# A change to a kernel

A Trainium2 kernel in raw Bass. Each change is traced through the code before it is run; then its result is given, and at the end why.

## The inputs

From the reference program:

~~~python
D_MODEL = 1024
BATCH = 1
SEQ = 256
DEPTH = 1
DEC_BATCH = 8
DEC_SEQ = 4
PAST_LEN = 1024
PAGE_SIZE = 128
CONV_CH = D_MODEL // 2
CONV_K = 3
N_HEADS = 8
N_KV_HEADS = 2
GROUP = N_HEADS // N_KV_HEADS
HEAD_DIM = 64
CMP_STRIDE = 16
CMP_LEN = 2 * CMP_STRIDE
CMP_HIDDEN = 2 * HEAD_DIM
SEL_BLOCK = 64
SEL_TOPN = 16
WINDOW = 512
BAND_BLOCK = 128
Q_BLOCK = 128
ROPE_THETA = 10000.0
PEER_HEADS = 8
PEER_NKEYS = 128
PEER_EXPERTS = PEER_NKEYS * PEER_NKEYS
PEER_QDIM = 256
PEER_HALF = PEER_QDIM // 2
PEER_TOPK = 16
PEER_BLOCK = 128
RMS_EPS = 1e-6
NEG = -1e30
FORCE_BONUS = 1e4
Q_W = N_HEADS * HEAD_DIM
KV_W = N_KV_HEADS * HEAD_DIM
IN_SIZES = (CONV_CH, CONV_CH, CONV_CH, Q_W, KV_W, KV_W, KV_W, KV_W, KV_W, KV_W, 3 * N_HEADS, 2 * D_MODEL)
IN_WIDTH = sum(IN_SIZES)
kernel_name = 'hybrid_shortconv_nsa_peer_step'
~~~

The reference program's inputs, by name, type and shape:

~~~text
x_prompt: float32 [1, 256, 1024]
x_sample: float32 [8, 4, 1024]
cache_cmp_k: float32 [1, 80, 128, 2, 64]
cache_cmp_v: float32 [1, 80, 128, 2, 64]
cache_slc_k: float32 [1, 80, 128, 2, 64]
cache_slc_v: float32 [1, 80, 128, 2, 64]
cache_win_k: float32 [1, 8, 512, 2, 64]
cache_win_v: float32 [1, 8, 512, 2, 64]
state_conv: float32 [1, 8, 2, 512]
page_table: int32 [8, 8]
norm_mix: float32 [1, 1024]
w_in: float32 [1, 1024, 4888]
conv_w: float32 [1, 3, 512]
cmp_pos_k: float32 [1, 32, 64]
cmp_w1_k: float32 [1, 32, 64, 128]
cmp_b1_k: float32 [1, 128]
cmp_w2_k: float32 [1, 128, 64]
cmp_pos_v: float32 [1, 32, 64]
cmp_w1_v: float32 [1, 32, 64, 128]
cmp_b1_v: float32 [1, 128]
cmp_w2_v: float32 [1, 128, 64]
q_norm: float32 [1, 64]
k_norm_cmp: float32 [1, 64]
k_norm_slc: float32 [1, 64]
k_norm_win: float32 [1, 64]
w_out_conv: float32 [1, 512, 1024]
w_out_nsa: float32 [1, 512, 1024]
w_o: float32 [1, 1024, 1024]
norm_ffn: float32 [1, 1024]
peer_wq: float32 [1, 1024, 2048]
peer_sub_keys: float32 [1, 8, 2, 128, 128]
peer_u: float32 [1, 16384, 1024]
peer_v: float32 [1, 16384, 1024]
~~~

## The kernel

This version passes the check below. Parts that the changes do not touch are left out, as marked.

~~~python
from contextlib import ExitStack
import numpy as np
import concourse.bass as bass
from concourse import mybir
D = 1024
SEQ = 256
NB = 8
NQ = 4
PAST = 1024
PAGE = 128
NPOOL = 80
NH, NG, R = 8, 2, 4
HD = 64
# ... lines 14 to 20 left out
P = 128
NS = NB * NQ
NT = SEQ + NS
# ... lines 24 to 27 left out
PAGES = PAST // PAGE
SETB = 4
# ... lines 30 to 45 left out
W_TOK, W_CONV, W_MG, W_YC, W_YN, W_O, W_Q, W_U, W_V, W_END = 0, 12, 24, 40, 44, 48, 56, 72, 200, 328
# ... lines 47 to 52 left out
CONST, NCONST = columns([("iota", P), ("ident", P), ("ones", P), ("cos", 3 * HD), ("sin", 3 * HD), ("causal", 2 * P),
                         ("cmpmask", 32), ("newmask", 2 * NS), ("winmask", NQ), ("ov", NSEL), ("forced", NSEL),
                         ("jp1", NSEL), ("rep", 2 * P), ("gsel", NH), ("iota16", PTOP)])
SMALL, NSMALL = columns([("norm_mix", KC), ("norm_ffn", KC), ("conv_w", 12), ("b1", 2), ("pos", 32),
                         ("state", 4 * NB * 2), ("gain", 12 * HD), ("kcgain", HD), ("w2", 2 * HD)])
ARENA = PK * NT
# ... lines 59 to 65 stand in the diff
                    ("tv", 3 * 128), ("ti", 128), ("ab", 256), ("abf", 256), ("gi", 9 * P), ("z8", 48), ("rr", 2 * NT)])
RT["cand"], RT["eq"] = (0, 2048), (2048, 4096)
assert USED <= HALF * NT, USED
# ... lines 69 to 76 stand in the diff
    return min(max(w_group(j) + 1, 0), GROUPS) * GRP
Q_TILES, U_TILES = 16, PK
POOL_LOW = (Q_TILES + 2, Q_TILES + ROUTE_AT + 2)
# ... lines 80 to 88 left out
def program(nc, A, O):
    with ExitStack() as ctx:
        def sb(name, shape, dt=F32):
            return ctx.enter_context(nc.sbuf_tensor(name, shape, dt))
        def sem(name):
            return ctx.enter_context(nc.semaphore(name))
        ps = ctx.enter_context(nc.psum_tensor("ps", [P, 8, 512], F32))
        with nc.sbuf_tensor("aux", [P, AUX], F32) as aux:
            pass
# ... lines 98 to 102 left out
        h2_hi = sb("h2_hi", [P, KC, NT], F32R)
        mov_hi.append(h2_hi[:, 0:2, :].rearrange("p k n -> p (k n)"))
        mov_lo.append(h2_hi[:, 2:4, :].rearrange("p k n -> p (k n)"))
# ... lines 106 to 111 stand in the diff
        ptab = sb("ptab", [1, 64], I32)
        oh = aux[:, HOT:HOT + 2 * GRP * 2 * P].rearrange("p (i x o c) -> p i x o c", i=2, x=GRP, o=2)
        with nc.sbuf_tensor("arena", [P, ARENA], F32) as arena:
            pass
# ... lines 116 to 122 left out
        bias = aux[:, STATS + 102 + 9 * NH:STATS + 104 + 9 * NH]
# ... lines 124 to 126 left out
        def M(name):
            a, b = SMALL[name]
            return sml[:, a:b]
        def ar(name, lo=0, n=None):
            a, b = AR[name]
            return arena[:, a + lo:(b if n is None else a + lo + n)]
# ... lines 133 to 140 left out
        ident = C("ident")
        rr = ar("rr").rearrange("p (i n) -> p i n", i=2)
        rr2 = rt("rr").rearrange("p (i n) -> p i n", i=2)
        hg = arena[:, 0:KC * NT].rearrange("p (k n) -> p k n", k=KC)
        rows = arena[:, :].rearrange("p (j n) -> p j n", n=NT)
        ptok = ar("b", 0, 3 * QKV).rearrange("p (t c) -> p t c", t=3)
        qn = ar("b", 3 * QKV, 768)
        qr = ar("b", 3 * QKV + 768, 768)
        tmpq = ar("b", 3 * QKV + 1536, 768)
        xsq = ar("b", 0, KC * NT).rearrange("p (k n) -> p k n", k=KC)
        xsq2 = ar("vset", 0, KC * NT).rearrange("p (k n) -> p k n", k=KC)
# ... lines 152 to 161 stand in the diff
        qbn = ar("qbn").rearrange("p (b m) -> p b m", b=NB)
        qbr = ar("qbr").rearrange("p (b m) -> p b m", b=NB)
        ksT, kwT = ar("ksT"), ar("kwT")
        zT = ar("z").rearrange("p (k n) -> p k n", k=4)
        oT = ar("oT").rearrange("p (r n) -> p r n", r=R)
        up = ar("up").rearrange("p (k n) -> p k n", k=4)
        us = ar("us").rearrange("p (k b n) -> p k b n", k=4, b=NB)
        vnew = ar("vnew").rearrange("p (t c) -> p t c", t=3)
        kcT = ar("kcT")
        vc = ar("vc").rearrange("p (b c) -> p b c", c=P)
        sec, hid = ar("sec"), ar("hid")
        kcn = ar("kcn").rearrange("p (t c) -> p t c", c=P)
# ... lines 174 to 177 left out
        S = Sems()
        def low_done(eng, e):
            eng.wait_ge(S["w_low_pool" if on_pool(e) else "w_low"], low_count(e))
        ring_in = [sem(f"ring_in{i}") for i in range(RING)]
        def link_on(eng, s):
            count = [0]
            def link(ins):
                count[0] += 1
                ins.then_inc(s, 1)
# ... lines 187 to 201 stand in the diff
            elif b == 2:
                eng.wait_ge(S["kcn_turned"], 5)
                eng.wait_ge(S["comp_out"], 10)
            elif b:
                eng.wait_ge(S["p_scored"], 4)
            if h == 2:
                eng.dma_start(kplaces[b % 4][2], A["cache_win_kT"][b]).then_inc(S[f"k_in{b % 4}_2"], 16)
                return
            for p in range(4):
                at = b * PAGES + 4 * h + p
                page = eng.value_load(ptab[0:1, at:at + 1], min_val=0, max_val=NPOOL - 1)
                eng.dma_start(kplaces[b % 4][h][:, p * P:(p + 1) * P], A["cache_slc_k"][bass.ds(page, 1)].rearrange("o p c -> (o p) c"))\
# ... lines 214 to 217 left out
        def slot_ready(eng, i):
            eng.wait_ge(ring_in[i % RING], 16 * (i // RING + 1))
        @block.sync
        def _(sp):
            for i in range(4):
                sp.dma_start(xT[:, 2 * i:2 * i + 2, :], A["xT"][:, 2 * i:2 * i + 2, :]).then_inc(S[f"x_in{i}"], 16)
            def load(i):
# ... lines 225 to 228 left out
                if i < W_CONV:
                    w = PIECES[i // 4][1]
                    sp.dma_start(ring[:, i % RING, 0:2 * w], A[f"wtok{i // 4}"][i % 4]).then_inc(ring_in[i % RING], 16)
                    return
                src = A["wT"][i - W_CONV] if i < W_YC else A["wout"][i - W_YC]
                sp.dma_start(ring[:, i % RING, :], src).then_inc(ring_in[i % RING], 16)
            for i in range(W_CONV):
                load(i)
                if i == RING - 1:
                    sp.dma_start(ar("a", 0, 4096), A["w1"]).then_inc(S["w1_in"], 16)
# ... lines 239 to 243 left out
            for i in range(W_CONV, W_U):
# ... lines 245 to 256 left out
                if i == W_YN - 1:
                    sp.dma_start(xT[:, :, :], A["xT"]).then_inc(S["x_again"], 16)
# ... lines 259 to 261 left out
                if i == W_Q - 1:
                    sp.dma_start(rt("sub"), A["sub"]).then_inc(S["sub_in"], 16)
            for j in range(PK):
                low_done(sp, W_U + j - RING - W_Q)
                sp.dma_start(ring[:, j % RING, :], A["uT"][j]).then_inc(ring_in[j % RING], 16)
            for t in range(PK):
                low_done(sp, W_V + t - RING - W_Q)
                sp.dma_start(ring[:, t % RING, :], A["v"][v_tile(t)]).then_inc(ring_in[t % RING], 16)
# ... lines 270 to 277 left out
        def _(pool):
            pool.memset(ar("qbn"), 0.0).then_inc(S["zeroed"], 1)
            pool.memset(ar("qbr"), 0.0).then_inc(S["zeroed"], 1)
            pool.memset(up[:, :, 0:2], 0.0).then_inc(S["zeroed"], 1)
            pool.memset(hid[:, :], 0.0).then_inc(S["zeroed"], 1)
            pool.dma_start(ptab[:, :], A["pages"]).then_inc(S["ptab_in"], 16)
            pool.wait_ge(S["ptab_in"], 16)
            def load_values(s):
                for b4 in range(SETB):
                    b = SETB * s + b4
                    for p in range(PAGES):
                        page = pool.value_load(ptab[0:1, b * PAGES + p:b * PAGES + p + 1], min_val=0, max_val=NPOOL - 1)
                        pool.dma_start(vset[s][:, (b4 * 8 + p) * P:(b4 * 8 + p + 1) * P],
                                       A["cache_slc_v"][bass.ds(page, 1)].rearrange("o p c -> (o p) c")).then_inc(S[f"v_in{s}"], 16)
                    pool.dma_start(vset[s][:, 4096 + b4 * 512:4096 + (b4 + 1) * 512].rearrange("p (t c) -> p t c", t=4),
                                   A["cache_win_v"][b].rearrange("(t p) c -> p t c", p=P)).then_inc(S[f"v_in{s}"], 16)
# ... lines 294 to 301 left out
            pool.wait_ge(S["comp_mm"], 10)
# ... lines 303 to 312 left out
        def _(act):
            act.dma_start(cst[:, :], A["consts"]).then_inc(S["consts_in"], 16)
            act.dma_start(sml[:, :], A["smalls"]).then_inc(S["smalls_in"], 16)
# ... lines 316 to 319 left out
            act.activation(rr[:, 1, :], rr[:, 0, :], ACT.Sqrt).then_inc(S["x_std"], 1)
            act.wait_ge(S["ptab_in"], 16)
            load_chunks(act, 2)
            for p, (c0, w) in enumerate(PIECES):
                act.wait_ge(S["slots_used"], 4 * (p + 1))
                for t, (n0, n) in enumerate(TILES):
                    act.activation(ptok[0:n, t, c0:c0 + w], ps[0:n, 3 * (p % 2) + t, 0:w], ACT.Copy).then_inc(S["tok_copied"], 1)
            def copy_cc(c):
# ... lines 328 to 330 left out
                act.activation(rr[:, 1, :], ps[:, 5, 0:NT], ACT.Copy).then_inc(S["cc_copied"], 1)
            for t, (n0, n) in enumerate(TILES):
# ... lines 333 to 335 left out
                for name, c in (("kc", C_KC), ("vc", C_VC)):
                    act.dma_start(O[name][n0:n0 + n, :], ptok[0:n, t, c:c + P]).then_inc(S["kv_rows_out"], 16)
                act.dma_start(O["vs"][n0:n0 + n, :], ptok[0:n, t, C_VS:C_VS + P]).then_inc(S["rows_out"], 16)
                copy_cc(t)
                act.wait_ge(S["qk_ready"], t + 1)
                act.dma_start(O["ks"][n0:n0 + n, :], qr[0:n, 512:640]).then_inc(S["k_rows_out"], 16)
                for v, src in enumerate([qr[0:n, 640:768], ptok[0:n, t, C_VS + P:C_VS + 2 * P]]):
                    done = S[["k_rows_out", "rows_out"][v]]
                    if t < 2:
                        act.dma_start(O[["kw", "vw"][v]][n0:n0 + n, :], src).then_inc(done, 16)
                    else:
                        act.dma_start(O[["wk", "wv"][v]][:, WINDOW - NQ:WINDOW, :], src).then_inc(done, 16)
                act.wait_ge(S["qk_turned"], t + 1)
                if t < 2:
                    act.activation(qnT[:, :, n0:n0 + n], ps[:, 0, :].rearrange("p (r n) -> p r n", r=R), ACT.Copy)
                    act.activation(qrT[:, :, n0:n0 + n], ps[:, 1, :].rearrange("p (r n) -> p r n", r=R), ACT.Copy)
# ... lines 352 to 358 stand in the diff
                    act.wait_ge(S["zeroed"], 4)
                    for i, q in enumerate((qbn, qbr)):
                        for g in range(NG):
                            for r in range(R):
                                act.activation(
                                    q[64 * g:64 * g + 64, :, 16 * g:16 * g + 16].rearrange("p b (q r) -> p b q r", r=R)[:, :, :, r],
                                    ps[64 * g:64 * g + 64, i, r * P:r * P + NS].rearrange("p (b q) -> p b q", b=NB), ACT.Copy)
                act.activation(ksT[:, n0:n0 + n], ps[:, 2, 0:n], ACT.Copy)
                act.activation(kwT[:, n0:n0 + n], ps[:, 2, P:P + n], ACT.Copy).then_inc(S["qT_copied"], 1)
# ... lines 368 to 370 left out
            act.wait_ge(S["u_ready"], 4)
            cstate = O["cstate"].rearrange("p (k n) -> p k n", k=4)
# ... lines 373 to 381 stand in the diff
                    act.wait_ge(S["kcn_var"], 1)
# ... lines 383 to 393 stand in the diff
                act.wait_ge(S["comp_out"], u + 1)
                if v == 0:
                    act.activation(kcn[0:n, t, :], ps[0:n, 5, 0:P], ACT.Copy).then_inc(S["cmp_copied"], 1)
                elif t < 4:
                    act.activation(vc[0:64, 2 * t:2 * t + 2, :], ps[0:64, 5, 0:256].rearrange("p (b c) -> p b c", b=2), ACT.Copy)\
                        .then_inc(S["cmp_copied"], 1)
                else:
                    act.activation(vc[0:16, 8, :], ps[0:16, 5, 0:P], ACT.Copy).then_inc(S["cmp_copied"], 1)
                if u == 7:
                    for t in range(5):
# ... lines 404 to 409 stand in the diff
                for c in range(4):
                    i = 4 * u + c
                    act.wait_ge(S["slots_used"], W_MG + i + 1)
                    act.activation(mg[:, i, :], ps[:, 6 + i % 2, 0:NT], ACT.Exp, scale=-1.0).then_inc(S["mg_exp"], 1)
                    if c == 0:
# ... lines 415 to 417 left out
                        for i8 in range(8):
                            last = act.activation(sc[:, i8 * nk:(i8 + 1) * nk], sc[:, i8 * nk:(i8 + 1) * nk], ACT.Exp,
                                                  bias=st[:, i8:i8 + 1], accum_out=st[:, 16 + i8:17 + i8])
# ... lines 421 to 423 left out
                act.activation(pT[:, 0:w // 2], ps[:, 0:2, :].rearrange("p b c -> p (b c)")[:, 0:w // 2], ACT.Copy)
                act.activation(pT[0:16, 2048:2560], ps[0:16, 4, :], ACT.Copy).then_inc(S["pT_act"], 1)
                act.wait_ge(S["po_mm"], u + 1)
                act.activation(oT[64 * g:64 * g + 64, :, qt * P:(qt + 1) * P],
                               ps[64 * g:64 * g + 64, 5, :].rearrange("p (r n) -> p r n", r=R), ACT.Copy).then_inc(S["po_copied"], 1)
            def sample_exps(s):
                act.wait_ge(S["sc_max"], s + 1)
                act.activation(sc[:, 1600:1663], sc[:, 1600:1663], ACT.Exp, bias=st[:, 2:3], accum_out=st[:, 10:11]).then_inc(S["sc_exp"], 1)
                act.wait_ge(S["ss_max"], s + 1)
                act.activation(sc[:, 0:1056], sc[:, 0:1056], ACT.Exp, bias=st[:, 0:1], accum_out=st[:, 8:9])
                act.activation(sc[:, 1056:1600], sc[:, 1056:1600], ACT.Exp, bias=st[:, 1:2], accum_out=st[:, 9:10]).then_inc(S["ss_exp"], 1)
# ... lines 435 to 453 stand in the diff
                if e >= 2:
                    act.wait_ge(S["hi_used"], e - 1)
                    low_done(act, e - 2)
                act.activation(w_hi[e % 2][:, :], ring[:, (W_Q + e) % RING, :], ACT.Copy).then_inc(S["w_high"], 1)
            for k in range(KC):
# ... lines 459 to 461 left out
                act.activation(hg_hi[:, k, :], hg[:, k, :], ACT.Copy).then_inc(S["hg_high"], 1)
# ... lines 463 to 468 left out
            for i in range(Q_TILES):
                w_high(i + 2)
                if i < KC:
                    act.wait_ge(S["h2_ready"], i + 1)
                    act.activation(h2_hi[:, i, :], hg[:, i, :], ACT.Copy).then_inc(S["h2_high"], 1)
            for t, (n0, n) in enumerate(TILES):
# ... lines 475 to 477 left out
                act.activation(rt("sp")[:, t * 2048:t * 2048 + w], ps[:, b0:b0 + 4, :].rearrange("p b c -> p (b c)")[:, 0:w], ACT.Copy)\
# ... lines 479 to 498 left out
            def mov_high(pp):
# ... lines 500 to 502 left out
                act.activation(mov_hi[pp % 2][:, :], arena[:, 2 * pp * NT:(2 * pp + 2) * NT], ACT.Copy).then_inc(S["mov_high"], 1)
# ... lines 504 to 527 left out
        def _(dve):
            link = link_on(dve, S["dve_order"])
            def mean_square(rr):
                dve.tensor_scalar(rr[:, 0, :], ps[:, 0, 0:NT], 1.0 / D, EPS, ALU.mult, ALU.add).then_inc(S["x_var"], 1)
            def scaled(out, k, gain, rr):
                return dve.scalar_tensor_tensor(out=out[:, k, :], in0=xT[:, k, :], scalar=gain[:, k:k + 1], in1=rr[:, 0, :],
# ... lines 534 to 537 left out
            mean_square(rr)
            dve.wait_ge(S["x_std"], 1)
            link(dve.reciprocal(rr[:, 0, :], rr[:, 1, :]))
# ... lines 541 to 546 stand in the diff
                dve.wait_ge(S["tok_copied"], 3 + t + 1)
                if t:
                    dve.wait_ge(S["qk_turned"], t)
                    dve.wait_ge(S["k_rows_out"], 32 * t)
                qk = ptok[0:n, t, 0:768]
                link(dve.tensor_tensor(tmpq[0:n, :], qk, qk, ALU.mult))
                link(dve.tensor_reduce(st[0:n, 0:12], heads(tmpq[0:n, :]), AX.X, ALU.add))
                dve.tensor_scalar(st[0:n, 0:12], st[0:n, 0:12], 1.0 / HD, EPS, ALU.mult, ALU.add).then_inc(S["qk_var"], 1)
# ... lines 555 to 557 left out
                link(dve.tensor_tensor(qn[0:n, :], qn[0:n, :], M("gain")[0:n, :], ALU.mult))
# ... lines 559 to 563 left out
                dve.tensor_tensor(qr[0:n, :], qr[0:n, :], tmpq[0:n, :], ALU.add).then_inc(S["qk_ready"], 1)
            cw = M("conv_w").rearrange("p (k c) -> p k c", k=3)
            def conv(c):
                dve.wait_ge(S["cc_copied"], c + 1)
                dve.wait_ge(S["slots_used"], W_CONV + 3 * c + 2)
                dve.tensor_tensor(up[:, c, 2:258], ps[:, 6, 0:SEQ], rr[:, 1, 0:SEQ], ALU.mult)
                dve.tensor_tensor(us[:, c, :, 2:6], ps[:, 6, SEQ:NT].rearrange("p (b n) -> p b n", b=NB),
                                  rr[:, 1, SEQ:NT].rearrange("p (b n) -> p b n", b=NB), ALU.mult).then_inc(S["u_ready"], 1)
                dve.wait_ge(S["u_ready"], c + 1)
                z_p, z_s = zT[:, c, 0:SEQ], zT[:, c, SEQ:NT].rearrange("p (b n) -> p b n", b=NB)
                dve.tensor_scalar(z_p, up[:, c, 0:SEQ], cw[:, 0, c:c + 1], None, ALU.mult)
                link(dve.tensor_scalar(z_s, us[:, c, :, 0:4], cw[:, 0, c:c + 1], None, ALU.mult))
                for k in (1, 2):
                    dve.scalar_tensor_tensor(out=z_p, in0=up[:, c, k:k + SEQ], scalar=cw[:, k, c:c + 1], in1=z_p, op0=ALU.mult, op1=ALU.add)
                    link(dve.scalar_tensor_tensor(out=z_s, in0=us[:, c, :, k:k + 4], scalar=cw[:, k, c:c + 1], in1=z_s, op0=ALU.mult, op1=ALU.add))
                dve.wait_ge(S["slots_used"], W_CONV + 3 * c + 3)
                dve.tensor_tensor(zT[:, c, :], ps[:, 7, 0:NT], zT[:, c, :], ALU.mult).then_inc(S["z_ready"], 1)
# ... lines 581 to 585 left out
            for t, (n0, n) in enumerate(TILES):
                dve.tensor_copy(vnew[0:n, t, :], ptok[0:n, t, C_VS:C_VS + 2 * P]).then_inc(S["vnew_ready"], 1)
            dve.wait_ge(S["gate_exp"], 3)
# ... lines 589 to 602 stand in the diff
                    continue
                dve.wait_ge(S["cmp_copied"], 5)
                k2 = kcn.rearrange("p t (g d) -> p (t g) d", d=HD)
                sq = ar("b", 0, 5 * P).rearrange("p (g d) -> p g d", d=HD)
                for n, lo, hi in ((P, 0, 8), (16, 8, 10)):
# ... lines 608 to 610 left out
                    link(dve.tensor_reduce(st[0:n, lo:hi], sq[0:n, lo:hi], AX.X, ALU.add))
                dve.tensor_scalar(st[:, 0:10], st[:, 0:10], 1.0 / HD, EPS, ALU.mult, ALU.add).then_inc(S["kcn_var"], 1)
                dve.wait_ge(S["kcn_std"], 1)
                link(dve.reciprocal(st[:, 0:10], st[:, 16:26]))
                for n, lo, hi in ((P, 0, 8), (16, 8, 10)):
                    link(dve.tensor_tensor(k2[0:n, lo:hi], k2[0:n, lo:hi], over(st[0:n, lo:hi], 2, HD), ALU.mult))
                    dve.tensor_tensor(k2[0:n, lo:hi], k2[0:n, lo:hi], over(M("kcgain")[0:n, :], 1, hi - lo), ALU.mult).then_inc(S["kcn_ready"], 1)
            for u in range(4):
# ... lines 619 to 623 left out
                cs = st[:, 32:96].rearrange("p (r c) -> p r c", r=R)
                link(dve.scalar_tensor_tensor(out=cs, in0=ps[:, 4, 0:64].rearrange("p (r c) -> p r c", r=R), scalar=SCALE,
                                              in1=over(C("cmpmask")[:, 16 * qt:16 * qt + 16], 1, R), op0=ALU.mult, op1=ALU.add))
# ... lines 627 to 649 left out
                dve.tensor_copy(pT[:, w // 2:w], ps[:, 0:4, :].rearrange("p b c -> p (b c)")[:, w // 2:w]).then_inc(S["pT_dve"], 1)
# ... lines 651 to 655 left out
            for s in range(2):
# ... lines 657 to 659 left out
                dve.tensor_reduce(rg[:, 3 * s:3 * s + 3], t24.rearrange("p e b -> p b e"), AX.X, ALU.add).then_inc(S["rg_ready"], 1)
# ... lines 661 to 666 left out
            def gate_conv(chunks):
                for m in chunks:
                    y_product(W_YC, m)
                    dve.tensor_tensor(mg[:, m, :], ps[:, 4 + m % 2, 0:NT], mg[:, m, :], ALU.mult).then_inc(S["yc_used"], 1)
            for s in range(2):
# ... lines 672 to 677 left out
                nm = C("newmask")[:, NS * s:NS * s + NS]
                dve.scalar_tensor_tensor(out=sc[:, 1024:1056], in0=ps[:, 3, 0:32], scalar=SCALE, in1=nm, op0=ALU.mult, op1=ALU.add)
                dve.scalar_tensor_tensor(out=sc[:, 1568:1600], in0=ps[:, 3, 32:64], scalar=SCALE, in1=nm, op0=ALU.mult, op1=ALU.add)
                link(dve.tensor_scalar(sc[:, 1056:1568], ps[:, 2, :], SCALE, None, ALU.mult))
                link(dve.tensor_tensor(sc[:, 1056:1060], sc[:, 1056:1060], C("winmask"), ALU.add))
                link(dve.tensor_reduce(st[:, 1:2], sc[:, 1056:1600], AX.X, ALU.max, negate=True))
                dve.wait_ge(S["sc_exp"], s + 1)
                link(dve.reciprocal(st[:, 10:11], st[:, 10:11]))
                dve.tensor_scalar(cn, cn, st[:, 10:11], None, ALU.mult).then_inc(S["cn_ready"], 1)
                dve.wait_ge(S["cn_turned"], s + 1)
# ... lines 688 to 695 stand in the diff
                link(dve.tensor_reduce(st[:, 12:13], blk, AX.X, ALU.min))
                link(dve.scalar_tensor_tensor(out=eq, in0=blk, scalar=st[:, 12:13], in1=C("jp1"), op0=ALU.is_equal, op1=ALU.mult))
                link(dve.tensor_reduce(st[:, 13:14], eq, AX.X, ALU.max))
                link(dve.tensor_scalar(eq, C("jp1"), st[:, 13:14], NEG, ALU.is_equal, ALU.mult))
                link(dve.scalar_tensor_tensor(out=sc[:, 0:1024].rearrange("p (j c) -> p j c", c=BLK),
                                              in0=ps[:, 0:2, :].rearrange("p b c -> p (b c)").rearrange("p (j c) -> p j c", c=BLK),
                                              scalar=SCALE, in1=over(eq[:, 0:16], 2, BLK), op0=ALU.mult, op1=ALU.add))
                dve.tensor_reduce(st[:, 0:1], sc[:, 0:1056], AX.X, ALU.max, negate=True).then_inc(S["ss_max"], 1)
                dve.wait_ge(S["ss_exp"], s + 1)
                link(dve.reciprocal(st[:, 8:10], st[:, 8:10]))
                link(dve.tensor_tensor(st[:, 8:10], st[:, 8:10], rg[:, 3 * s + 1:3 * s + 3], ALU.mult))
# ... lines 707 to 720 stand in the diff
                    dve.wait_ge(S["merged"], m)
                link(dve.tensor_tensor(mt, ps[:, 4 + m % 2, 0:NT], mg[:, 8 + m, :], ALU.mult))
                dve.tensor_tensor(mg[:, m, :], mg[:, m, :], mt, ALU.add).then_inc(S["merged"], 1)
# ... lines 724 to 730 left out
            for m in range(KC):
                dve.wait_ge(S["slots_used"], W_O + m + 1)
                dve.tensor_tensor(xT[:, m, :], xT[:, m, :], ps[:, 2 + m % 2, 0:NT], ALU.add).then_inc(S["x1_ready"], 1)
                dve.wait_ge(S["x1_ready"], m + 1)
                dve.tensor_scalar(hg[:, m, :], xT[:, m, :], M("norm_ffn")[:, m:m + 1], None, ALU.mult).then_inc(S["hg_ready"], 1)
# ... lines 736 to 851 left out
            for dh in range(2):
                dve.wait_ge(S["lo_used"], Q_TILES + U_TILES + PK - 1 + dh)
                for m in range(4):
                    x = xT[:, 4 * dh + m, :]
                    dve.tensor_tensor(x, x, ps[:, VBANK[dh][m], 0:NT], ALU.add).then_inc(S["y_ready"], 1)
        @block.tensor
        def _(pe):
# ... lines 859 to 884 left out
            def conv_chunks(c):
# ... lines 886 to 890 left out
                if c:
                    pe.wait_ge(S["u_ready"], c)
                project(W_CONV + 3 * c + 1, 6, xT).then_inc(S["slots_used"], 1)
                if c:
                    pe.wait_ge(S["z_ready"], c)
# ... lines 896 to 921 stand in the diff
                else:
                    pe.wait_ge(S["qT_copied"], t)
                for i, q in enumerate((qn, qr)):
                    for r in range(R):
                        pe.transpose(ps[:, i, r * P:r * P + n], q[0:n, r * P:(r + 1) * P], ident[0:n, 0:n])
                if t < 2:
                    for v, c in enumerate((C_KC, C_VC)):
                        pe.transpose(ps[:, 2, (2 + v) * P:(3 + v) * P], ptok[:, t, c:c + P], ident)
# ... lines 930 to 941 stand in the diff
                pe.wait_ge(S["hid_ready"], u + 1)
                if u:
                    pe.wait_ge(S["cmp_copied"], u)
                w2 = M("w2")[:, v * HD:(v + 1) * HD]
                if v == 0 or t == 4:
                    for g in range(NG):
                        last = pe.matmul(ps[0:n, 5, g * HD:(g + 1) * HD], hid[:, g * n:(g + 1) * n], w2, start=True, stop=True)
                else:
                    for b in range(2):
                        for g in range(NG):
# ... lines 952 to 961 stand in the diff
                if u == 8:
                    for t in range(5):
                        n = P if t < 4 else 16
                        pe.wait_ge(S["kcn_ready"], 1 if t < 4 else 2)
                        if t >= 2:
                            pe.wait_ge(S["kcT_copied"], t - 1)
                        pe.transpose(ps[:, 6 + t % 2, 0:n], kcn[0:n, t, :], ident[0:n, 0:n]).then_inc(S["kcn_turned"], 1)
            pe.wait_ge(S["kcT_copied"], 5)
            pe.wait_ge(S["cmp_copied"], 10)
            pe.wait_ge(S["vnew_ready"], 3)
            for u in range(4):
                qt, g = u // 2, u % 2
# ... lines 974 to 979 left out
                for r in range(R):
                    pe.matmul(ps[:, 4, 16 * r:16 * r + 16], qnT[lane, r, n0:n0 + P], kcT[lane, 4 * P:4 * P + 16], start=True, stop=True)
# ... lines 982 to 990 left out
                for i in range(8):
                    for kt in range(qt + 1):
                        x = i * (qt + 1) + kt
                        pe.transpose(flat[:, x * P:(x + 1) * P], sc[:, x * P:(x + 1) * P], ident)
                for r in range(R):
# ... lines 996 to 1015 left out
            def score(s):
                if s:
                    pe.wait_ge(S["spT_act"], s)
                    pe.wait_ge(S["spT_dve"], s)
                for b4 in range(SETB):
                    b = SETB * s + b4
                    rows = slice(32 * b4, 32 * b4 + 32)
                    pe.matmul(ps[rows, 3, 0:NS], qbr[:, b, :], ksT[:, SEQ:NT], start=True, stop=True)
                    pe.matmul(ps[rows, 3, NS:2 * NS], qbr[:, b, :], kwT[:, SEQ:NT], start=True, stop=True)
# ... lines 1025 to 1028 left out
            def turn_compressed(s):
                pe.wait_ge(S["cn_ready"], s + 1)
                pe.transpose(ps[0:63, 3, 128:256], sc[:, 1600:1663], ident).then_inc(S["cn_turned"], 1)
            def block_scores(s):
                pe.wait_ge(S["p4_ready"], s + 1)
                pe.matmul(ps[:, 3, 256:256 + NSEL], pT[0:63, 2080:2208], C("ov")[0:63, :], start=True, stop=True).then_inc(S["blk_mm"], 1)
            def conv_out(chunks):
                for m in chunks:
                    if m >= 2:
                        pe.wait_ge(S["yc_used"], m - 1)
                    last = project(W_YC + m // 2, 4 + m % 2, zT, 4, (m % 2) * 512)
                    last.then_inc(S["slots_used" if m % 2 else "y_even"], 1)
            def turn_weights(s):
                pe.wait_ge(S["s_weights"], s + 1)
                for i in range(12):
                    c0 = i * P if i < 8 else 1056 + (i - 8) * P
                    pe.transpose(ps[:, i // 4, (i % 4) * P:(i % 4 + 1) * P], sc[:, c0:c0 + P], ident)
# ... lines 1046 to 1070 stand in the diff
            turn_compressed(0)
            block_scores(0)
# ... lines 1073 to 1089 stand in the diff
                if m >= 2:
                    pe.wait_ge(S["merged"], m - 1)
                last = project(W_YN + m // 2, 4 + m % 2, oT, 4, (m % 2) * 512)
# ... lines 1093 to 1101 left out
            def split_tile(e, bank, mov_hi, mov_lo):
                pe.wait_ge(S["w_high"], e + 1)
                for k in range(KC):
                    if e == 0:
                        pe.wait_ge(S["hg_low"], k + 1)
                    for mov in (mov_hi, mov_lo):
                        last = pe.matmul(ps[:, bank, 0:NT], w_hi[e % 2][:, k * P:(k + 1) * P], mov[:, k, :],
                                         start=(k == 0 and mov is mov_hi), stop=False, skip_group_check=True)
# ... lines 1110 to 1194 left out
def constants():
# ... lines 1196 to 1200 left out
    pos = np.concatenate([np.arange(SEQ), np.tile(PAST + np.arange(NQ), NB)]).astype(f)
# ... lines 1202 to 1239 left out
def kernel(x_prompt, x_sample, cache_cmp_k, cache_cmp_v, cache_slc_k, cache_slc_v, cache_win_k, cache_win_v, state_conv,
# ... lines 1241 to 1248 left out
    cut = np.cumsum([0, 512, 512, 512, 512, P, P, P, P, P, P, 24, 2048])
    cb, cc, ch, q, kc, vc, ks, vs, kw, vw, ng, mg = (w[:, cut[i]:cut[i + 1]] for i in range(12))
# ... lines 1251 to 1263 left out
    w1 = np.stack([a(cmp_w1_k)[0], a(cmp_w1_v)[0]])
    feed["w1"] = w1.reshape(2, 16, 2 * HD, P).transpose(2, 0, 1, 3).reshape(P, 4096)
    pos = np.stack([a(cmp_pos_k)[0], a(cmp_pos_v)[0]])
    state = a(state_conv)[0].reshape(NB, 2, 4, P).transpose(3, 2, 0, 1).reshape(P, 4 * NB * 2)
    gain = np.concatenate([np.tile(a(q_norm)[0], 8), np.tile(a(k_norm_slc)[0], 2), np.tile(a(k_norm_win)[0], 2)])
    feed["smalls"] = np.concatenate([
        a(norm_mix)[0].reshape(KC, P).T, a(norm_ffn)[0].reshape(KC, P).T,
        a(conv_w)[0].reshape(3, 4, P).transpose(2, 0, 1).reshape(P, 12), np.stack([a(cmp_b1_k)[0], a(cmp_b1_v)[0]], 1),
        pos.reshape(2, 16, 2 * HD).transpose(2, 0, 1).reshape(P, 32), state, np.tile(gain, (P, 1)),
# ... lines 1273 to 1287 left out
    arrays, A, O = {}, {}, {}
    for name, v in feed.items():
        v = np.ascontiguousarray(v)
        arrays["in_" + name] = v
        A[name] = nc.dram_tensor("in_" + name, v.shape, mybir.dt.from_np(v.dtype), kind="ExternalInput").ap()
    shapes = {"yT": (P, KC, NT), "kc": (NT, P), "vc": (NT, P), "ks": (NT, P), "vs": (NT, P), "kw": (SEQ, P), "vw": (SEQ, P),
              "wk": (NB, WINDOW, P), "wv": (NB, WINDOW, P), "cstate": (P, 4 * 18)}
    for name, shape in shapes.items():
        O[name] = nc.dram_tensor("out_" + name, shape, F32, kind="ExternalOutput").ap()
# ... lines 1297 to 1308 left out
~~~

## The check

Each version is built for the chip and then run in the instruction-level simulator with its race detector on. The run must end, and the outputs must be finite and agree with the reference within bounds. A version can fail by a data race, a semaphore race, a deadlock, NaN or inf, wrong values, a read of memory that it has not written, or a refusal by the build. The simulator fills memory that was never written with NaN and refuses most reads of bytes that still belong to an earlier tile.

## Change 1, to the kernel above

~~~diff
--- before.py
+++ after.py
@@ -59,7 +59,7 @@
 AR, USED = columns([("a", 10752), ("b", 6984), ("qnT", 1024), ("qrT", 1024), ("qbn", 256), ("qbr", 256), ("ksT", NT),
                     ("kwT", NT), ("z", 4 * NT), ("oT", 4 * NT), ("up", 4 * 258), ("us", 4 * NB * 6), ("vnew", 768),
                     ("kcT", 4 * P + 16), ("vc", 9 * P), ("sec", 256), ("hid", 256), ("kcn", 5 * P),
-                    ("vset", 6144), ("kring", 1536), ("xcp", 512), ("rr", 2 * NT)])
+                    ("vset", 6144), ("kring", 1536), ("xcp", 544), ("rr", 2 * NT)])
 assert USED <= ARENA, (USED, ARENA)
 UP0 = HALF * NT
 RT, USED = columns([("qq", 16 * NT), ("sub", 2048), ("sp", 3 * 2048), ("lv", 256), ("li", 256), ("lf", 256),
@@ -69,8 +69,13 @@
 STATS = NCONST + NSMALL
 LISTS, HOT = P, P + 3 * NT
 AUX = max(STATS + 96 + 9 * NH + 8, HOT + 2 * GRP * 2 * P)
-UNITS = [(t, v) for v in range(2) for t in range(5)]
+UNITS = [(t, v) for v in range(2) for t in (4, 0, 1, 2, 3)]
 PAGED = [u for u, (t, v) in enumerate(UNITS) if t < 4]
+XCS = 5
+def mm_count(u):
+    return {1: 1, 2: 2, 0: 3}[u] if u < 3 else u + 1
+def comp_bank(u):
+    return 3 + u % 2 if u else 0
 def w_group(j):
     return j - ROUTE_AT
 def weighed_before(j):
@@ -106,6 +111,8 @@
         with nc.sbuf_tensor("xT", [P, KC, NT], F32) as xT:
             pass
         h2_lo = sb("h2_lo", [P, KC, NT], F32R)
+        with nc.sbuf_tensor("xc_more", [P, 2 * 2048], F32) as xc_more:
+            pass
         w_hi, w_lo = [None] * 2, [None] * 2
         for i in range(2):
             w_hi[i], w_lo[i] = sb(f"w_hi{i}", [P, 1024], F32R), sb(f"w_lo{i}", [P, 1024], F32R)
@@ -152,10 +159,12 @@
         mg = ar("b", 0, 16 * NT).rearrange("p (k n) -> p k n", k=16)
         mt = ar("b", 16 * NT, NT)
         w1 = ar("a", 0, 4096).rearrange("p (v k f) -> p v k f", v=2, k=16)
-        xc = ar("a", 4096, 6144).rearrange("p (i j k g c) -> p i j k g c", i=3, j=16, k=8, g=NG)
-        xcp = ar("xcp").rearrange("p (v k g c) -> p v k g c", v=2, k=8, g=NG)
+        xc = [x.rearrange("p (j k g c) -> p j k g c", j=16, k=8, g=NG) for x in
+              [ar("a", 4096 + 2048 * i, 2048) for i in range(3)] + [xc_more[:, 2048 * i:2048 * i + 2048] for i in range(2)]]
+        xcp = ar("xcp").rearrange("p (v k x) -> p v k x", v=2, k=8)
         sc = ar("a", 0, 2048)
         pT = ar("a", 2048, 2560)
+        ow = ar("a", 2048 + 2208, P)
         vset = [ar("vset"), ar("a", 4608, 6144)]
         qnT = ar("qnT").rearrange("p (r n) -> p r n", r=R)
         qrT = ar("qrT").rearrange("p (r n) -> p r n", r=R)
@@ -187,15 +196,15 @@
                 eng.wait_ge(s, count[0])
             return link
         kplaces = [[ar("kring", 512 * h, 512) for h in range(3)], [ar("qnT", 512 * h, 512) for h in range(3)],
-                   [ar("up", 0, 512), ar("up", 512, 512), ar("kcn", 0, 512)], [ar("qnT", 1536, 512), ar("xcp"), ar("sec", 0, 512)]]
+                   [ar("up", 0, 512), ar("up", 512, 512), ar("kcn", 0, 512)], [ar("qnT", 1536, 512), ar("xcp", 0, 512), ar("sec", 0, 512)]]
         def load_chunks(eng, i):
             t, v = UNITS[PAGED[i]]
-            if i >= 3:
-                eng.wait_ge(S["comp_mm"], PAGED[i - 3] + 1)
+            if i >= XCS:
+                eng.wait_ge(S["comp_mm"], mm_count(PAGED[i - XCS]))
             for j in range(16):
                 page = eng.value_load(ptab[0:1, 16 * t + j:16 * t + j + 1], min_val=0, max_val=NPOOL - 1)
-                eng.dma_start(xc[:, i % 3, j, :, :, :].rearrange("p k g c -> p (k g c)"),
-                              A["cache_cmp_" + "kv"[v]][bass.ds(page, 1)].rearrange("o p c -> (o p) c")).then_inc(S[f"xc_in{i % 6}"], 16)
+                eng.dma_start(xc[i % XCS][:, j, :, :, :].rearrange("p k g c -> p (k g c)"),
+                              A["cache_cmp_" + "kv"[v]][bass.ds(page, 1)].rearrange("o p c -> (o p) c")).then_inc(S[f"xc_in{i}"], 16)
         def load_keys(eng, b, h):
             if b >= 4:
                 eng.wait_ge(S["k_scored"], 3 * (b - 4) + h + 1)
@@ -352,7 +361,7 @@
                     for v in range(2):
                         for g in range(NG):
                             for s2 in range(2):
-                                act.activation(xcp[64 * s2:64 * s2 + 64, v, :, g, 8 * t:8 * t + 8],
+                                act.activation(xcp[64 * s2:64 * s2 + 64, v, :, 16 * g + 8 * t:16 * g + 8 * t + 8],
                                                ps[64 * g:64 * g + 64, 2, 256 + v * P:256 + (v + 1) * P]
                                                .rearrange("p (c k s) -> p s k c", k=8, s=2)[:, s2, :, :], ACT.Copy)
                 else:
@@ -373,9 +382,6 @@
             act.dma_start(cstate[:, :, 0:2], up[:, :, 256:258]).then_inc(S["conv_out"], 16)
             for k in range(4):
                 act.dma_start(cstate[:, k, 2:18].rearrange("p (b n) -> p b n", b=NB), us[:, k, :, 4:6]).then_inc(S["conv_out"], 16)
-            for name, count in (("kv_rows_out", 6), ("rows_out", 6), ("k_rows_out", 6), ("conv_out", 5)):
-                act.wait_ge(S[name], 16 * count)
-            act.wait_ge(S["vnew_ready"], 3)
             for u, (t, v) in enumerate(UNITS):
                 n = P if t < 4 else 16
                 if u == 6:
@@ -383,11 +389,15 @@
                     act.activation(st[:, 16:26], st[:, 0:10], ACT.Sqrt).then_inc(S["kcn_std"], 1)
                 if u:
                     act.wait_ge(S["hid_ready"], u)
-                act.wait_ge(S["comp_mm"], u + 1)
-                act.activation(sec[:, 0:2 * n], ps[:, 3 + u % 2, 256:256 + 2 * n], ACT.Copy).then_inc(S["sec_copied"], 1)
+                act.wait_ge(S["comp_mm"], mm_count(max(u, 0)))
+                act.activation(sec[:, 0:2 * n], ps[:, comp_bank(u), 256:256 + 2 * n], ACT.Copy).then_inc(S["sec_copied"], 1)
                 act.wait_ge(S["hid_sum"], u + 1)
                 if u:
                     act.wait_ge(S["comp_out"], u)
+                if u % 5 == 0:
+                    act.wait_ge(S["bias_ready"], v + 1)
+                if u == 8:
+                    act.wait_ge(S["conv_out"], 16 * 5)
                 L = 64 if t < 4 else 16
                 view = lambda x: x[:, 0:2 * n].rearrange("p (g c) -> p g c", c=L)[:, :, 0:L - 1]
                 act.activation(view(hid), view(sec), ACT.Gelu, bias=bias[:, v:v + 1]).then_inc(S["hid_ready"], 1)
@@ -404,6 +414,9 @@
                         n = P if t < 4 else 16
                         act.wait_ge(S["kcn_turned"], t + 1)
                         act.activation(kcT[:, t * P:t * P + n], ps[:, 6 + t % 2, 0:n], ACT.Copy).then_inc(S["kcT_copied"], 1)
+            for name, count in (("kv_rows_out", 6), ("rows_out", 6), ("k_rows_out", 6)):
+                act.wait_ge(S[name], 16 * count)
+            act.wait_ge(S["vnew_ready"], 3)
             for u in range(4):
                 qt, g = u // 2, u % 2
                 nk = P * (qt + 1)
@@ -435,19 +448,23 @@
             def copy_weights(s):
                 act.wait_ge(S["sp_turned"], s + 1)
                 act.activation(pT[:, 0:1024], ps[:, 0:2, :].rearrange("p b c -> p (b c)"), ACT.Copy).then_inc(S["spT_act"], 1)
+            def copy_values(s):
+                act.wait_ge(S["so_mm"], s + 1)
+                act.activation(ow, ps[:, 7, 0:P], ACT.Copy).then_inc(S["so_kept"], 1)
             def copy_heads(s):
-                act.wait_ge(S["so_mm"], s + 1)
+                act.wait_ge(S["so_turned"], s + 1)
                 for g in range(NG):
-                    for r in range(R):
-                        last = act.activation(
-                            oT[64 * g:64 * g + 64, r, SEQ + 16 * s:SEQ + 16 * s + 16].rearrange("p (b q) -> p b q", b=SETB),
-                            ps[64 * g:64 * g + 64, 7, 0:P].rearrange("p (b g q r) -> p b g q r", b=SETB, g=NG, q=NQ)[:, :, g, :, r], ACT.Copy)
+                    last = act.activation(
+                        oT[64 * g:64 * g + 64, :, SEQ + 16 * s:SEQ + 16 * s + 16].rearrange("p r (b q) -> p r b q", b=SETB),
+                        ps[64 * g:64 * g + 64, 7, P:2 * P].rearrange("p (b g q r) -> p g r b q", b=SETB, g=NG, q=NQ)[:, g, :, :, :], ACT.Copy)
                 last.then_inc(S["so_copied"], 1)
             sample_exps(0)
             copy_weights(0)
+            copy_values(0)
             sample_exps(1)
             copy_heads(0)
             copy_weights(1)
+            copy_values(1)
             copy_heads(1)
             def w_high(e):
                 act.wait_ge(ring_in[(W_Q + e) % RING], 16 * ((W_Q + e) // RING + 1))
@@ -541,6 +558,7 @@
             for k in range(KC):
                 scaled(xT, k, M("norm_mix"), rr).then_inc(S["h_ready"], 1)
             dve.wait_ge(S["zeroed"], 4)
+            dve.tensor_copy(xcp[:, :, :, 32:34], M("pos").rearrange("p (v h k) -> p v k h", v=2, h=2)).then_inc(S["pos_in"], 1)
             dve.tensor_copy(us[:, :, :, 0:2], M("state").rearrange("p (k b n) -> p k b n", k=4, b=NB))
             heads = lambda x: x.rearrange("p (h d) -> p h d", d=HD)
             def head_rows(t, n):
@@ -589,14 +607,15 @@
             for t, (n0, n) in enumerate(TILES):
                 link(dve.tensor_scalar(sg[0:n, t, :], sg[0:n, t, :], 1.0, None, ALU.add))
                 dve.reciprocal(sg[0:n, t, :], sg[0:n, t, :]).then_inc(S["gate_ready"], 1)
-            dve.wait_ge(S["cbias_mm"], 1)
-            dve.tensor_tensor(bias[:, :], ps[:, 7, 0:2], M("b1"), ALU.add)
             for u, (t, v) in enumerate(UNITS):
                 n = P if t < 4 else 16
-                dve.wait_ge(S["comp_mm"], u + 1)
+                dve.wait_ge(S["comp_mm"], mm_count(u))
                 dve.wait_ge(S["sec_copied"], u + 1)
                 L = 64 if t < 4 else 16
-                f = ps[:, 3 + u % 2, 0:2 * n].rearrange("p (g c) -> p g c", c=L)
+                if t == 4:
+                    link(dve.tensor_tensor(bias[:, v:v + 1], ps[:, comp_bank(u), 32:33], M("b1")[:, v:v + 1], ALU.add))
+                    dve.tensor_tensor(bias[:, v:v + 1], ps[:, comp_bank(u), 289:290], bias[:, v:v + 1], ALU.add).then_inc(S["bias_ready"], 1)
+                f = ps[:, comp_bank(u), 0:2 * n].rearrange("p (g c) -> p g c", c=L)
                 s3 = sec[:, 0:2 * n].rearrange("p (g c) -> p g c", c=L)
                 dve.tensor_tensor(s3[:, :, 0:L - 1], f[:, :, 0:L - 1], s3[:, :, 1:L], ALU.add).then_inc(S["hid_sum"], 1)
                 if u != 5:
@@ -688,8 +707,7 @@
                 g32, p4 = pT[0:63, 2048:2080], pT[0:63, 2080:2208]
                 link(dve.tensor_reduce(g32, ps[0:63, 3, 128:256].rearrange("p (a r) -> p a r", r=R), AX.X, ALU.add))
                 dve.tensor_copy(p4.rearrange("p (a r) -> p a r", r=R), over(g32, 2, R)).then_inc(S["p4_ready"], 1)
-                if s == 0:
-                    gate_conv((0, 1))
+                gate_conv((0, 1) if s == 0 else (4,))
                 dve.wait_ge(S["blk_mm"], s + 1)
                 blk, eq = st[:, 32:49], st[:, 52:69]
                 link(dve.tensor_tensor(blk, ps[:, 3, 256:273], C("forced"), ALU.add))
@@ -707,14 +725,14 @@
                 dve.tensor_scalar(cg, cn, rg[:, 3 * s:3 * s + 1], None, ALU.mult)
                 dve.tensor_scalar(sc[:, 0:1056], sc[:, 0:1056], st[:, 8:9], None, ALU.mult)
                 dve.tensor_scalar(sc[:, 1056:1600], sc[:, 1056:1600], st[:, 9:10], None, ALU.mult).then_inc(S["s_weights"], 1)
-                gate_conv((2, 3) if s == 0 else (4, 5))
+                gate_conv((2, 3) if s == 0 else (5, 6))
                 dve.wait_ge(S["sp_turned"], s + 1)
                 if s:
                     dve.wait_ge(S["so_mm"], s)
                 dve.tensor_copy(pT[:, 1024:1536], ps[:, 2, :])
                 dve.tensor_copy(pT[0:32, 1536:1792], ps[0:32, 3, 0:256])
                 dve.tensor_copy(pT[0:63, 1792:1920], ps[0:63, 3, 256:384]).then_inc(S["spT_dve"], 1)
-            gate_conv((6, 7))
+            gate_conv((7,))
             for m in range(KC):
                 y_product(W_YN, m)
                 if m:
@@ -896,26 +914,28 @@
                 project(W_CONV + 3 * c + 2, 7, xT).then_inc(S["slots_used"], 1)
             def comp_in(u):
                 t, v = UNITS[u]
-                if u == 0:
+                if u == 1:
                     pe.wait_ge(S["w1_in"], 16)
                 if t < 4:
                     i = PAGED.index(u)
-                    pe.wait_ge(S[f"xc_in{i % 6}"], 256 * (i // 6 + 1))
-                if u >= 2:
+                    pe.wait_ge(S[f"xc_in{i}"], 256)
+                elif v == 0:
+                    pe.wait_ge(S["pos_in"], 1)
+                if u >= 3:
                     pe.wait_ge(S["hid_sum"], u - 1)
                 for half in range(2):
                     for k in range(8):
                         if t < 4:
-                            src = xc[:, i % 3, :, k, :, :].rearrange("p j g c -> p g j c")
-                            dst = ps[:, 3 + u % 2, 256 * half:256 * half + 256].rearrange("p (g j c) -> p g j c", g=NG, j=16)
+                            src = xc[i % XCS][:, :, k, :, :].rearrange("p j g c -> p g j c")
+                            dst = ps[:, comp_bank(u), 256 * half:256 * half + 256].rearrange("p (g j c) -> p g j c", g=NG, j=16)
                         else:
-                            src, dst = xcp[:, v, k, :, :], ps[:, 3 + u % 2, 256 * half:256 * half + 32].rearrange("p (g c) -> p g c", g=NG)
+                            src, dst = xcp[:, v, k, :], ps[:, comp_bank(u), 256 * half:256 * half + 34]
                         last = pe.matmul(dst, w1[:, v, 8 * half + k, :], src, start=(k == 0), stop=(k == 7))
                 last.then_inc(S["comp_mm"], 1)
             for t, (n0, n) in enumerate(TILES):
                 conv_chunks(t)
                 if t < 2:
-                    comp_in(t)
+                    comp_in(1 + t)
                 pe.wait_ge(S["qk_ready"], t + 1)
                 if t == 0:
                     pe.wait_ge(S["tok_copied"], 9)
@@ -930,12 +950,10 @@
                 pe.transpose(ps[:, 2, 0:n], qr[0:n, 512:640], ident[0:n, 0:n])
                 pe.transpose(ps[:, 2, P:P + n], qr[0:n, 640:768], ident[0:n, 0:n]).then_inc(S["qk_turned"], 1)
             conv_chunks(3)
+            pe.wait_ge(S["qT_copied"], 3)
+            comp_in(0)
+            comp_in(3)
             pe.wait_ge(S["z_ready"], 4)
-            for v in range(2):
-                for k in range(16):
-                    last = pe.matmul(ps[:, 7, v:v + 1], w1[:, v, k, :], M("pos")[:, 16 * v + k:16 * v + k + 1], start=(k == 0), stop=(k == 15))
-            last.then_inc(S["cbias_mm"], 1)
-            pe.wait_ge(S["qT_copied"], 3)
             def comp_out(u):
                 t, v = UNITS[u]
                 n = P if t < 4 else 16
@@ -952,10 +970,12 @@
                             last = pe.matmul(ps[0:64, 5, b * P + g * HD:b * P + (g + 1) * HD], hid[:, g * P + b * 64:g * P + b * 64 + 64], w2,
                                              start=True, stop=True)
                 last.then_inc(S["comp_out"], 1)
-            for u in range(2, 10):
+            comp_out(0)
+            comp_out(1)
+            for u in range(4, 10):
                 comp_in(u)
-                if u == 2:
-                    comp_out(0)
+                if u == 4:
+                    comp_out(2)
                 comp_out(u - 1)
                 if u == 9:
                     comp_out(9)
@@ -1046,25 +1066,29 @@
                 pe.transpose(ps[0:32, 3, 0:P], sc[:, 1024:1056], ident)
                 pe.transpose(ps[0:32, 3, P:2 * P], sc[:, 1568:1600], ident)
                 pe.transpose(ps[0:63, 3, 2 * P:3 * P], sc[:, 1664:1727], ident).then_inc(S["sp_turned"], 1)
-            def weigh_values(s, b4):
-                if b4 == 0:
-                    if s:
-                        pe.wait_ge(S["so_copied"], s)
-                    pe.wait_ge(S["spT_act"], s + 1)
-                    pe.wait_ge(S["spT_dve"], s + 1)
-                    pe.wait_ge(S[f"v_in{s}"], 16 * 9 * SETB)
-                    o = ps[:, 7, 0:P]
-                    pe.matmul(o, vnew[0:NS, 2, 0:P], pT[0:NS, 1536:1664], start=True, stop=False, skip_group_check=True)
-                    pe.matmul(o, vnew[0:NS, 2, P:2 * P], pT[0:NS, 1664:1792], start=False, stop=False, skip_group_check=True)
-                b = SETB * s + b4
-                o = ps[:, 7, 32 * b4:32 * b4 + 32]
-                pe.matmul(o, vc[0:63, b, :], pT[0:63, 1792 + 32 * b4:1824 + 32 * b4], start=False, stop=False, skip_group_check=True)
-                for i in range(12):
-                    v0 = (8 * b4 + i) * P if i < 8 else 4096 + (4 * b4 + i - 8) * P
-                    last = pe.matmul(o, vset[s][:, v0:v0 + P], pT[:, i * P + 32 * b4:i * P + 32 * b4 + 32], start=False,
-                                     stop=(b4 == 3 and i == 11), skip_group_check=True)
-                if b4 == 3:
-                    last.then_inc(S["so_mm"], 1)
+            def weigh_values(s):
+                if s:
+                    pe.wait_ge(S["so_copied"], s)
+                pe.wait_ge(S["spT_act"], s + 1)
+                pe.wait_ge(S["spT_dve"], s + 1)
+                pe.wait_ge(S[f"v_in{s}"], 16 * 9 * SETB)
+                o = ps[:, 7, 0:P]
+                pe.matmul(o, pT[0:NS, 1536:1664], vnew[0:NS, 2, 0:P], start=True, stop=False, skip_group_check=True)
+                pe.matmul(o, pT[0:NS, 1664:1792], vnew[0:NS, 2, P:2 * P], start=False, stop=False, skip_group_check=True)
+                for i in range(13):
+                    for b4 in range(SETB):
+                        o = ps[32 * b4:32 * b4 + 32, 7, 0:P]
+                        if i == 12:
+                            last = pe.matmul(o, pT[0:63, 1792 + 32 * b4:1824 + 32 * b4], vc[0:63, SETB * s + b4, :], start=False, stop=True,
+                                             skip_group_check=True)
+                            continue
+                        v0 = (8 * b4 + i) * P if i < 8 else 4096 + (4 * b4 + i - 8) * P
+                        pe.matmul(o, pT[:, i * P + 32 * b4:i * P + 32 * b4 + 32], vset[s][:, v0:v0 + P], start=False, stop=False,
+                                  skip_group_check=True)
+                last.then_inc(S["so_mm"], 1)
+            def turn_values(s):
+                pe.wait_ge(S["so_kept"], s + 1)
+                pe.transpose(ps[:, 7, P:2 * P], ow, ident).then_inc(S["so_turned"], 1)
             score(0)
             pe.wait_ge(S["rg_ready"], 2)
             conv_out((0, 1))
@@ -1073,17 +1097,17 @@
             conv_out((2, 3))
             turn_weights(0)
             score(1)
-            weigh_values(0, 0)
+            weigh_values(0)
+            conv_out((4,))
+            turn_values(0)
             turn_compressed(1)
-            weigh_values(0, 1)
+            conv_out((5,))
             block_scores(1)
-            weigh_values(0, 2)
-            weigh_values(0, 3)
-            conv_out((4, 5))
+            conv_out((6,))
             turn_weights(1)
-            conv_out((6, 7))
-            for b4 in range(SETB):
-                weigh_values(1, b4)
+            conv_out((7,))
+            weigh_values(1)
+            turn_values(1)
             pe.wait_ge(S["so_copied"], 2)
             pe.wait_ge(S["yc_used"], KC)
             for m in range(KC):
~~~

### Trace

1. Hunks in order.
   - `xcp` grows from 512 to 544.
   - `UNITS` puts t=4 first; `XCS`, `mm_count` and `comp_bank` are new.
   - `xc_more` (4096 fp32) is laid where w_hi/w_lo will sit; `xc` becomes five places; `xcp` is viewed as (v k x); `ow` is new.
   - `load_chunks` gets new waits and semaphores `xc_in0..7`.
   - ACT writes xcp at 16g+8t. Its row-output waits move after the compression loop, and `bias_ready` and `conv_out` waits enter the loop.
   - `copy_values`/`copy_heads` use `so_kept` and `so_turned`.
   - DVE copies pos into xcp, forms bias per v, and redistributes gate_conv.
   - PE reorders `comp_in` and `comp_out`, drops `cbias_mm`, swaps operands in `weigh_values`, adds `turn_values`, and reorders the conv_out calls.

2. Space. PK=128 and NT=288 give ARENA 36864. The AR sum is 10752+6984=17736; +2048=19784; +512=20296; +576=20872; +2304=23176; +1032=24208; +192=24400; +768=25168; +528=25696; +1152=26848; +512=27360; +640=28000; +6144=34144; +1536=35680; +544=36224; +576=36800. That leaves 64 fp32, so the assertion holds. `xc_more` covers 4·1024 fp32, exactly the two w_hi and two w_lo tensors allocated next.

3. Is `xc_more` still read when w_hi is written? `w_high` runs on ACT after the whole compression loop, which waits on every comp_mm count. w_low needs ring slot W_Q=56, whose load follows far later slots_used counts. No overlap in time is visible.

4. Chunk reuse. PAGED = [1,2,3,4,6,7,8,9]. i=5 refills xc[0] after mm_count(1)=1; i=6 refills xc[1] after mm_count(2)=2; i=7 refills xc[2] after mm_count(3)=4. PE issues comp_in in the order 1, 2, 0, 3, so counts 1, 2, 3, 4 match those units. Each chunk now has its own semaphore, waited for at 256 = 16·16. Sound.

5. Bias arithmetic. Columns 32 and 33 of each (v,k) row hold pos for half 0 and half 1. Half 0 lands its part in PSUM column 32, and half 1 lands its part in 256+33=289. DVE adds exactly these to b1. The pos view "(v h k)" matches the old index 16v+8h+k. `pos_in` orders the write before comp_in(0), and qT_copied≥3 orders ACT's xcp copies. Values are right.

6. Banks. comp_bank: u0→0, u1→4, u2→3, u3→4, u4→3. Bank 0 is free after qT_copied 3. Bank 4 is rewritten by u=3, so PE must know that DVE has finished u=1; the line is `if u >= 3: pe.wait_ge(S["hid_sum"], u - 1)`, which is hid_sum≥2. That protects the bank. What remains is whether hid_sum can reach 2 at that place in PE's stream.

7. PE's stream from there, as printed:
   - `conv_chunks(3)`, then qT_copied≥3.
   - `comp_in(0)`: no hid_sum wait, and comp_mm becomes 3.
   - `comp_in(3)`: waits xc_in2≥256, then hid_sum≥2.
   - Only later come z_ready≥4, `comp_out(0)` and `comp_out(1)`.

   The engine's sequence does not step past a wait, so comp_out stays 0 until hid_sum reaches 2.

8. ACT's stream in the unit loop.
   - u=0: comp_mm≥3 is met, the sec copy makes sec_copied 1, hid_sum≥1 and bias_ready≥1 follow, and the gelu makes hid_ready 1. Next comes `act.wait_ge(S["comp_out"], u + 1)`, that is comp_out≥1, before the kcn copy and before the loop turns.
   - u=1: hid_ready≥1 and comp_mm≥1, then the sec copy that would make sec_copied 2.

   The diff's hunk covers old lines 383 to 393, and the comp_out wait is the line straight after, so no line moves it out of the iteration.

9. DVE's stream. u=0: comp_mm≥3 and sec_copied≥1 are met, bias is formed, and hid_sum becomes 1. u=1: comp_mm≥1 is met, then `dve.wait_ge(S["sec_copied"], u + 1)` asks for 2. hid_sum 2 comes only after that wait.

10. Could another increment break the cycle? hid_sum has its single increment in the printed DVE loop, sec_copied its single one in the ACT loop, and comp_out its single one in comp_out(u). The values then stand at hid_sum 1, sec_copied 1, comp_out 0. PE waits for hid_sum 2, DVE for sec_copied 2, ACT for comp_out 1, and comp_out(0) lies behind PE's wait. The cycle closes.

11. Contrast with the old order as a test of this reading. There comp_in(2) asked only for hid_sum≥1, was followed by comp_out(0) and comp_out(1), and comp_in(3) with hid_sum≥2 came afterwards. ACT could therefore pass comp_out≥1 and reach u=1. The new comp_in(3) has moved ahead of comp_out(0) with its threshold of 2. Later trips are fine on their own: comp_in(4) asks for hid_sum 3 and comp_out(1) already stands before it.

12. Remaining places, briefly. The moved row-output waits: DVE's `sq` covers b columns 0..639, while the DMA sources in ptok tile 0 start at column 768 (C_KC), so they do not meet; mg is written after the moved waits. The `up` reload waits for comp_out 10, which implies the new conv_out wait at u=8. `weigh_values` writes 32-row quadrants after one full-bank start, so the bits are set on all 128 columns and later matmuls accumulate. The transpose into columns 128..255 comes after accumulation has ended. copy_heads reads [64, r, b, q] with three free dims, legal for ACT reading PSUM.

13. Weighing. Nothing before the stall shows an unordered access: bank 3/4 use by comp_in(1) and comp_in(2) follows conv_chunks(0), whose own token-copy waits are in left-out lines. The build shows no size or operand problem. The three-way wait among PE, DVE and ACT depends on no timing and arises on every schedule, ahead of the sample attention changes. The forecast is a hang at comp_in(3).

Verdict before the run: it deadlocks (chance of passing: 3 in 100).

### Result

The version deadlocked.

~~~text
DeadlockException: Deadlock detected!
simulate(): machine quiescent with 42 timeline(s) still parked — deadlock:
  core 0 I-3055: parked on SemWait { wait: SyncWait { sync_type: semaphore, id: 115, ant_name: Some("comp_mm"), wait_mode: sem_ge_imm, wait_value: Some(4), wait_reg: None }, receive_overhead_ns: 8 }
  core 0 I-4631: parked on SemWait { wait: SyncWait { sync_type: semaphore, id: 118, ant_name: Some("comp_out"), wait_mode: sem_ge_imm, wait_value: Some(1), wait_reg: None }, receive_overhead_ns: 8 }
  core 0 I-7172: parked on SemWait { wait: SyncWait { sync_type: semaphore, id: 167, ant_name: Some("sec_copied"), wait_mode: sem_ge_imm, wait_value: Some(2), wait_reg: None }, receive_overhead_ns: 7 }
  core 0 I-841: parked on SemWait { wait: SyncWait { sync_type: semaphore, id: 111, ant_name: Some("slots_used"), wait_mode: sem_ge_imm, wait_value: Some(25), wait_reg: None }, receive_overhead_ns: 0 }
  core 0 I-9723: parked on SemWait { wait: SyncWait { sync_type: semaphore, id: 168, ant_name: Some("hid_sum"), wait_mode: sem_ge_imm, wait_value: Some(2), wait_reg: None }, receive_overhead_ns: 29 }
[cut]
~~~

## Trying a fix

Steps 7 to 10 found this cycle. Among the parked waits are PE's `hid_sum` 2 in `comp_in(3)`, DVE's `sec_copied` 2 and ACT's `comp_out` 1; the list is cut. The repair issues `comp_out(0)` before `comp_in(3)` while keeping bank 4's guard.

~~~diff
--- before.py
+++ after.py
@@ -953,5 +953,4 @@
             pe.wait_ge(S["qT_copied"], 3)
             comp_in(0)
-            comp_in(3)
             pe.wait_ge(S["z_ready"], 4)
             def comp_out(u):
@@ -972,4 +971,5 @@
                 last.then_inc(S["comp_out"], 1)
             comp_out(0)
+            comp_in(3)
             comp_out(1)
             for u in range(4, 10):
~~~

`comp_out(0)` needs only `hid_ready` 1, so ACT reaches unit 1 and `hid_sum` reaches 2 before `comp_in(3)` needs it. The order of `comp_mm` stays 1, 2, 0, 3, so `mm_count` and the chunk refills still fit. The sum wait still protects bank 4. Unrun so far are the regrouped value matmuls and the later row-output waits; these are the main risk. Chance of passing: 77 in 100.

The patched version passed the check.

The pass confirms that the new order breaks the ring; the patched version was not run on a chip. The patch cures the fault and keeps `comp_in(3)`'s guard. It gives up issuing `comp_in(3)` ahead of unit 0's `comp_out` and of the line `pe.wait_ge(S["z_ready"], 4)` before it. The regrouped value matmuls passed with the rest, untested alone.

## Why change 1 failed

The rule is that an in-order stream issues nothing behind an unmet wait, so no awaited increment may depend on work placed behind the wait. The deadlock follows from the order of the printed streams. Before the change, `comp_out(0)` and `comp_out(1)` preceded `comp_in(3)`. A chip would hang too (not run): the Trainium skill's page "Debugging Trainium Hangs" names an unsatisfiable set of semaphore waits as a usual cause.

The trace in hindsight. The forecast was right, and steps 7 to 10 decided it. Step 12 rests on a guess where it places the DMA sources at column 768, since the value of `C_KC` is left out. Step 13 leans on left-out lines for the early bank use, as it says. The deadlock settles that no left-out line breaks the ring. The failing run left the swapped `weigh_values` operands and the bias sum untested; the patched version keeps those lines and passed in the simulator.

To carry over. When a call that contains a wait is moved ahead of other work on the same in-order stream, follow the awaited count through the other engines and check that none of the increments needed to reach it depends on work now placed behind the wait.
